# A change to a kernel

A Trainium2 kernel in raw Bass. Each change is traced through the code before it is run; then its result is given, and at the end why.

## The inputs

From the reference program:

~~~python
D_MODEL = 1024
BATCH = 1
SEQ = 256
DEPTH = 2
N_MIXERS = 2
N_META = 16
GDN_HEADS = 8
GDN_HEAD_DIM = 128
GDN_WIDTH = GDN_HEADS * GDN_HEAD_DIM
GDN_CONV = 4
CHUNK = 64
META_PAD = (-N_META) % CHUNK
SC_WIDTH = D_MODEL
SC_CONV = 3
D_FF = 2816
FFN_CONV = 3
N_LAYERS_A = (DEPTH + 1) // 2
N_LAYERS_B = DEPTH // 2
ALPHA = (2.0 * DEPTH) ** 0.25
BETA_INIT = (8.0 * DEPTH) ** -0.25
LN_EPS = 1e-5
RMS_EPS = 1e-6
L2_EPS = 1e-6
Q_BLOCK = 128
P_DIM = 256
MLA_HEADS = 8
MLA_NOPE = 64
MLA_ROPE = 32
MLA_V = 64
Q_LORA = 256
KV_LORA = 256
ROPE_BASE = 10000.0
SB_HEADS = 8
SB_DIM = 64
FOX_HEADS = 16
FOX_DIM = 64
D_FF_2 = ((-(-8 * D_MODEL // 3)) + 255) // 256 * 256
DEEPNORM_ALPHA = (2.0 * DEPTH) ** 0.25
DEEPNORM_BETA = (8.0 * DEPTH) ** -0.25
N_EVEN = (DEPTH + 1) // 2
N_ODD = DEPTH // 2
IN_A = Q_LORA + KV_LORA + MLA_ROPE
IN_B = 3 * SB_HEADS * SB_DIM
IN_C = 3 * FOX_HEADS * FOX_DIM + FOX_HEADS
MIX_A = MLA_HEADS * MLA_V + SB_HEADS * SB_DIM
def setup_inputs(seed=0):
    out = dict(first_inputs(seed))
    for name, value in second_inputs(seed + 1).items():
        if name != "x":
            out[name + "_2"] = value
    return out
def setup_inputs(seed=0):
    import zlib
    import numpy as np
    out = dict(_drawn_inputs(seed))
    spreads = {}
    factors = {'a_norm': 8.0, 'a_q_norm_2': 8.0, 'a_kv_norm_2': 8.0, 'ple_b_gate_2': 8.0}
    for name, (base, spread) in spreads.items():
        noise = np.random.default_rng([zlib.crc32(name.encode()), seed]).standard_normal(out[name].shape)
        drawn = base * np.exp(spread * noise) if base else spread * noise
        out[name] = __import__('jax').numpy.asarray(drawn.astype(out[name].dtype))
    for name, factor in factors.items():
        out[name] = (out[name] * factor).astype(out[name].dtype)
    return out
~~~

## The kernel

This version passes the check below. Parts that the changes do not touch are left out, as marked.

~~~python
from contextlib import ExitStack
import numpy as np
import concourse.bass as bass
from concourse import mybir
F32 = mybir.dt.float32
F32R = mybir.dt.float32r
ALU = mybir.AluOpType
ACT = mybir.ActivationFunctionType
AX = mybir.AxisListType.X
P = 128
D = 1024
KT = D // P
SEQ, META = 256, 16
L = SEQ + META
FF = 2816
FT = FF // P
# ... lines 17 to 21 left out
RING = 4
N_MIX, N_FFN0, N_B, N_FFN1 = SEQ + 6, SEQ + 4, SEQ + 2, SEQ
# ... lines 24 to 28 left out
U = {}
NU = 0
for _n, _c in _SIZES:
    U[_n] = NU
# ... lines 33 to 38 left out
for _n, _c in _PARAMS:
# ... lines 40 to 54 left out
DOWN_ORDER = [4, 5, 6, 7, 0, 1, 2, 3]
ROWS = ["a_out", "down0", "b_out", "down1", "m_out", "down2", "f_out", "down3"]
ROW_UNITS = [dict(_SIZES)[_n] for _n in ROWS]
ROW_BASE = {}
_at = 0
for _n, _c in zip(ROWS, ROW_UNITS):
    for _j in range(_c):
        ROW_BASE[U[_n] + _j] = _at + _j
    _at += _c
NEXT = ["up0", "b_in", "up1", "m_in", "up2", "gate0", "up3", "gate1"]
# ... lines 65 to 68 left out
X_SETS = ["h0", "gdn", "ln0", "ln1", "b", "ln2", "ln3", "x3", "att", "ln4", "ln5", "ple", "fox", "ln6", "ln7"]
X_HI_BEFORE, X_LO_BEFORE = {}, {}
# ... lines 71 to 77 stand in the diff
    names = ["gates", "decay1", "decay2", "decay3", "decay4", "mean", "ss_k", "rk"]
# ... lines 79 to 98 left out
def build(nc, w, h0, par, ca, cb, cs, pin, out):
    with ExitStack() as ctx:
        sems = {}
        def S(name):
            if name not in sems:
                sems[name] = ctx.enter_context(nc.semaphore(name))
            return sems[name]
        def sb(name, shape, dt=F32, where=ctx):
            return where.enter_context(nc.sbuf_tensor(name, shape, dt))
        raw = sb("raw", [P, RING, D])
        w_hi = sb("w_hi", [P, RING, D], F32R)
        w_lo = sb("w_lo", [P, RING, D], F32R)
        h = sb("h", [P, KT, L])
        r = sb("r", [P, KT, L])
        sq = sb("sq", [P, KT, L])
        x_hi = sb("x_hi", [P, KT, L], F32R)
        x_lo = sb("x_lo", [P, KT, L], F32R)
# ... lines 116 to 127 left out
        bank = [ctx.enter_context(nc.psum_tensor(f"bank{i}", [P, 512], F32)) for i in range(8)]
        acc, misc = bank[:4], bank[4:]
# ... lines 130 to 173 left out
        cv = sb("cv", [P, 2, N_MIX])
# ... lines 175 to 184 stand in the diff
        mask_r = sb("mask_r", [P, 2, P], F32R)
        stat = sb("stat", [P, 2, 3, 2])
        with ExitStack() as ffn:
            a_hi = sb("a_hi", [P, FT, N_FFN0], F32R, where=ffn)
# ... lines 189 to 194 stand in the diff
            c_hi = sb("c_hi", [P, 4, SEQ], F32R, where=att)
# ... lines 196 to 204 left out
        with ExitStack() as fox:
# ... lines 206 to 213 stand in the diff
            return (prob, probT)[j // 2][:, j % 2, 0:SEQ]
        def CBv(name, rows=slice(0, P)):
            return con_b[rows, CB[name]:CB[name] + dict(_CONST_B)[name]]
        block = ctx.enter_context(nc.Block())
# ... lines 218 to 223 stand in the diff
            return t.rearrange("p a (b two n) -> p a b two n", two=2, n=1 << lv)[:, :, :, side, :]
# ... lines 225 to 237 left out
        def one_head(base, hd, sign=0):
# ... lines 239 to 243 left out
        def _(sp):
            sp.dma_start(raw[:, 0, :], w[0]).then_inc(S("raw0"), 16)
            for half in range(2):
                sp.dma_start(h[:, 4 * half:4 * half + 4, :], h0[:, 4 * half:4 * half + 4, :]).then_inc(S(f"h0_in{half}"), 16)
# ... lines 248 to 262 left out
        def units(eng, u0, n, body):
            pre = RING if u0 < RING < n else 0
            full = (n - pre) // RING
            full = full if full > 1 else 0
# ... lines 267 to 272 left out
            for b in range(pre + full * RING, n):
# ... lines 274 to 277 left out
        def _(pe):
# ... lines 279 to 282 left out
            def three(o, wh, wl, xh, xl, first, last):
# ... lines 284 to 290 stand in the diff
                    for k in range(KT):
# ... lines 292 to 299 stand in the diff
                units(pe, u0 + (x_set is not None), n - (x_set is not None), body)
            def first_pair(u0, N, x_set, order, released):
                hi, lo = X_HI_BEFORE[x_set], X_LO_BEFORE[x_set]
                for i, k in enumerate(order):
                    c = slice(k * P, k * P + P)
                    for q, u in enumerate((u0, u0 + 1)):
                        if i == 0:
                            pe.wait_ge(S("lo_ready"), u + 1)
                            pe.wait_ge(S("acc_used"), released + q if released < u0 else u0)
                            pe.wait_ge(S("x_hi"), hi + 1)
                        elif q == 0:
                            pe.wait_ge(S("x_hi"), hi + i + 1)
                        o = acc[u % RING][:, 0:N]
                        mm = pe.matmul(o, w_hi[:, u % RING, c], x_hi[:, k, 0:N], start=(i == 0), stop=False)
                        if i == q == 0 and owed[0]:
                            mm.then_inc(S("unit_done"), 1)
                            owed[0] = 0
                        pe.matmul(o, w_lo[:, u % RING, c], x_hi[:, k, 0:N], start=False, stop=False)
                for i, k in enumerate(order):
                    pe.wait_ge(S("x_ready"), lo + i + 1)
                    c = slice(k * P, k * P + P)
                    for u in (u0, u0 + 1):
                        mm = pe.matmul(acc[u % RING][:, 0:N], w_hi[:, u % RING, c], x_lo[:, k, 0:N], start=False, stop=(i == KT - 1))
                        if i == KT - 1:
                            mm.then_inc(S("unit_done"), 1)
# ... lines 325 to 331 left out
            def mean_of_h(c, N):
                pe.wait_ge(S("h_sum"), c + 1)
                pe.matmul(misc[3][:, 0:N], C("ones"), hs[:, 0:N], start=True, stop=True).then_inc(S("h_mean"), 1)
            def row_stage(n, N, operand):
                u0, nk = U[ROWS[n]], ROW_UNITS[n]
                def parts(u, s, k, m):
                    c = slice(m * P, m * P + P)
                    xh, xl = operand(k, N)
                    return bank[m][:, 0:N], w_hi[:, s % RING, c], w_lo[:, s % RING, c], xh, xl
                def ready(u, k):
                    pe.wait_ge(S("lo_ready"), u + 1)
                    if nk == FT:
# ... lines 344 to 365 stand in the diff
                    mm = three(*parts(u0 + nk - 2, u0 + nk - 2, nk - 2, m), False, False)
                    if j == KT - 1:
                        mm.then_inc(S("unit_done"), 1)
                    three(*parts(u0 + nk - 1, u0 + nk - 1, nk - 1, m), False, True).then_inc(S("bank_done"), 1)
                owed[0] = 1
            def hidden(k, N):
# ... lines 372 to 377 stand in the diff
                mean_of_h(n + 1, N)
                panels(u0 + 24, 2 * FT - 24, N + 2)
                pe.wait_ge(S("hm_set"), n + 2)
            panels(U["ba"], 1, L, "h0")
# ... lines 382 to 610 left out
            row_stage(0, N_MIX, tile_of_x)
            ups(0, U["up0"], N_MIX)
            row_stage(1, N_FFN0, hidden)
            after_norm(1, U["b_in"], N_FFN0)
            panels(U["b_in"] + 2, 10, N_FFN0 + 2)
# ... lines 616 to 622 stand in the diff
                n = tiles // 2
                for j in range(n):
                    s = u0 + j
                    slot = s % RING
                    pe.wait_ge(S("lo_ready"), s + 1)
                    for i in range(2):
                        for kk in range(2):
                            k = 2 * j + kk
                            wc = slice(kk * 512, kk * 512 + 512)
                            tk = slice(i * P, i * P + P)
                            o = banks[i][:, 0:512]
                            f, l = k == 0, k == tiles - 1
                            pe.matmul(o, xh[:, k, tk], w_hi[:, slot, wc], start=f, stop=False)
                            pe.matmul(o, xl[:, k, tk], w_hi[:, slot, wc], start=False, stop=False)
                            mm = pe.matmul(o, xh[:, k, tk], w_lo[:, slot, wc], start=False, stop=l)
                    mm.then_inc(S("unit_done"), 1)
            def four(u, xh, xl, banks):
                slot = u % RING
# ... lines 641 to 686 left out
            def softmax_heads(n, base, scores, v):
                def score(hd):
                    if base + hd >= 2:
                        pe.wait_ge(S("sm_max"), base + hd - 1)
                    scores(hd).then_inc(S("sm_scores"), 1)
                def turn(hd):
                    g = base + hd
# ... lines 694 to 700 left out
                def times_v(hd):
                    g = base + hd
# ... lines 703 to 708 stand in the diff
                    pe.matmul(ob[rows, 0:256], v(0, hd), pT[:, 0:256], start=True, stop=False)
# ... lines 710 to 720 left out
            pe.wait_ge(S("acc_used"), U["m_out"])
# ... lines 722 to 765 left out
            row_stage(4, SEQ, tile_of_x)
            def ffn_and_ple(i, n, up, dn, proj, gate):
                ups(n - 1, up, SEQ)
                row_stage(n, SEQ, hidden)
                pe.wait_ge(S("p_split"), 1)
                pe.wait_ge(S("acc_used"), dn + 2)
                four(proj, p_hi[:, i], p_lo[:, i], proj_out(gate, 0))
                pe.wait_ge(S("acc_used"), dn + 4)
                four(proj + 1, p_hi[:, i], p_lo[:, i], proj_out(gate, 1))
                first_pair(gate, SEQ + 2, f"ln{n}", LAST_ORDER[n], dn + 5)
                variance(n, SEQ)
# ... lines 777 to 792 stand in the diff
            ffn_and_ple(1, 7, U["up3"], U["down3"], U["proj1"], U["gate1"])
        @block.scalar
        def _(act):
            A = nc.scalar.activation
            def loaded(u, s):
                slot = s % RING
                act.wait_ge(S(f"raw{slot}"), (u - slot) * 4 + 16 if not isinstance(u, int) else 16 * (u // RING + 1))
                return slot
            def row_mean(u, s):
                if s in ROW_BASE:
                    slot = loaded(u, s)
                    if ROW_BASE[s]:
                        act.wait_ge(S("w_mean"), u + (ROW_BASE[s] - s))
                    A(unused[:, :], raw[:, slot, :], ACT.Identity, scale=-1.0 / D, accum_out=negmean[:, slot:slot + 1]).then_inc(S("w_mean"), 1)
            def split(u, s):
                if s >= NU:
                    return
                slot = loaded(u, s)
                if s >= RING:
                    act.wait_ge(S("unit_done"), u - (RING - 1))
                if s in ROW_BASE:
                    act.wait_ge(S("w_mean"), u + (ROW_BASE[s] - s + 1))
                    A(w_hi[:, slot, :], raw[:, slot, :], ACT.Identity, bias=negmean[:, slot:slot + 1]).then_inc(S("hi_ready"), 1)
                else:
                    A(w_hi[:, slot, :], raw[:, slot, :], ACT.Copy).then_inc(S("hi_ready"), 1)
            def ahead(u, s):
                split(u + RING, s + RING)
                row_mean(u + (RING + 1), s + RING + 1)
            def layer_norm(n, N):
                u0, nk = U[ROWS[n]], ROW_UNITS[n]
                full = (nk - 8) // RING
# ... lines 824 to 851 left out
            def mean_read(c, N):
                act.wait_ge(S("h_mean"), c)
                A(hm[:, 0:N], misc[3][:, 0:N], ACT.Copy, scale=1.0 / D).then_inc(S("hm_set"), 1)
            x_hi_n = [0]
# ... lines 856 to 986 left out
            def up_phase(u0, N, conv):
                base = ups[0] * FT
                cbase = sum(up_conv[:ups[0]]) * FT
                def pair(u, s, j):
                    par = (s - u0) // 2 % 2
                    jb = j + base
                    M = N
                    act.wait_ge(S("unit_done"), u + 1)
                    ahead(u, s)
                    act.wait_ge(S("ffn_tu"), jb + 1)
                    if conv is not None:
                        M = N - 2
                        A(cv[:, par, 0:M], tu[:, par, 0:M], ACT.Copy, scale=par_col(conv, j * 3)).then_inc(S("ffn_tap0"), 1)
                        act.wait_ge(S("ffn_taps"), j + (cbase + 1))
                        A(sl[:, par, 0:M], cv[:, par, 0:M], ACT.Silu, bias=wbs[:, par:par + 1]).then_inc(S("ffn_silu"), 1)
                    else:
                        A(sl[:, par, 0:M], tu[:, par, 0:M], ACT.Silu, bias=tu[:, par, N:N + 1]).then_inc(S("ffn_silu"), 1)
                    act.wait_ge(S("unit_done"), u + 2)
                    ahead(u + 1, s + 1)
                    act.wait_ge(S("ffn_product"), jb + 1)
                    A(at(a_hi, j, slice(0, M)), av[:, par, 0:M], ACT.Copy).then_inc(S("a_hi"), 1)
# ... lines 1008 to 1013 left out
                with act.Fori(0, 3) as i:
                    for b in range(2):
                        pair(i * RING + (u0 + 24 + 2 * b), u0 + 24 + 2 * b, i * 2 + (12 + b))
                for j in range(18, FT):
                    pair(u0 + 2 * j, u0 + 2 * j, j)
# ... lines 1019 to 1022 left out
            def b_tile(u, s, j):
# ... lines 1024 to 1026 left out
                A(av[:, 0, 0:N_FFN0], tu[:, 0, 0:N_FFN0], ACT.Identity, bias=tu[:, 0, N_FFN0:N_FFN0 + 1]).then_inc(S("b_c"), 1)
# ... lines 1028 to 1044 stand in the diff
            act.wait_ge(S("con_b_in"), 16)
# ... lines 1046 to 1048 left out
            A(p_hi[:, :, :, :], p_raw[:, :, :, :], ACT.Copy).then_inc(S("p_hi"), 1)
            deviation(3, SEQ)
            for j in range(5):
                u = U["m_in"] + j
                act.wait_ge(S("unit_done"), u + 1)
                ahead(u, u)
                if j < 4:
                    act.wait_ge(S("acc_used"), u + 1)
                    A(sq[:, j, 0:SEQ], smx[:, j, 0:SEQ], ACT.Square, bias=smx[:, j, SEQ:SEQ + 1]).then_inc(S("c_sq"), 1)
            for k in range(KT):
                act.wait_ge(S("ln_scaled"), k + 1)
                A(x_hi[:, k, 0:SEQ], r[:, k, 0:SEQ], ACT.Identity, bias=par_col("ln_b3", k)).then_inc(S("x_hi"), 1)
# ... lines 1061 to 1156 left out
                    o_high(hd // 2 - 1, 4, 8 + hd - 1)
# ... lines 1158 to 1163 stand in the diff
                up_phase(up, SEQ, None)
                layer_norm(n, SEQ)
                for j in range(2):
                    u = proj + j
                    act.wait_ge(S("unit_done"), u + 1)
                    if i == 1 and j == 0:
                        act.wait_ge(S("ple_h"), KT)
                    for m in range(4):
                        a = A(pp[:, 4 * j + m, :], proj_out(gate, j)[m], ACT.Copy)
# ... lines 1173 to 1175 left out
                for m in range(KT):
                    u = gate + m
                    act.wait_ge(S("unit_done"), u + 1)
# ... lines 1179 to 1192 stand in the diff
            ahead(u, u)
            for j in range(16):
                u = U["f_qk"] + j
                act.wait_ge(S("unit_done"), u + 1)
                o, g = acc[u % RING], 2 * (j % 8)
# ... lines 1198 to 1200 left out
                else:
                    A(k_f[0:64, g, :], o[0:64, 0:SEQ], ACT.Copy)
                    A(k_f[64:128, g + 1, :], o[64:128, 0:SEQ], ACT.Copy).then_inc(S("f_hi"), 1)
# ... lines 1204 to 1210 stand in the diff
            A(fl[0:16, 1, :], fl[0:16, 1, :], ACT.Exp, scale=-1.0).then_inc(S("f_act"), 1)
            act.wait_ge(S("f_act"), 2)
# ... lines 1213 to 1218 stand in the diff
                for j in range(4):
# ... lines 1220 to 1227 stand in the diff
            ffn_and_ple(1, 7, U["up3"], U["down3"], U["proj1"], U["gate1"])
        @block.vector
        def _(dve):
            V = nc.vector
            x_hi_n = [0]
# ... lines 1233 to 1237 left out
            def split(u, s):
                if s >= NU:
                    return
                slot = s % RING
                dve.wait_ge(S("hi_ready"), u + 1)
                if s in ROW_BASE:
                    V.scalar_tensor_tensor(out=w_lo[:, slot, :], in0=raw[:, slot, :], scalar=negmean[:, slot:slot + 1], in1=w_hi[:, slot, :].bitcast(F32), op0=ALU.add, op1=ALU.subtract).then_inc(S("lo_ready"), 1)
                else:
                    V.tensor_tensor(w_lo[:, slot, :], raw[:, slot, :], w_hi[:, slot, :].bitcast(F32), ALU.subtract).then_inc(S("lo_ready"), 1)
            def ahead(u, s):
                split(u + RING - 1, s + RING - 1)
            def x_low(src, N, step):
                for k in range(0, KT, step):
                    x_hi_n[0] += 1
                    dve.wait_ge(S("x_hi"), x_hi_n[0] + 0)
                    a = V.tensor_tensor(x_lo[:, k:k + step, 0:N], src[:, k:k + step, 0:N], x_hi[:, k:k + step, 0:N].bitcast(F32), ALU.subtract)
                    a.then_inc(S("x_ready"), step)
            def layer_norm(n, N, off):
                u0, nk = U[ROWS[n]], ROW_UNITS[n]
                full = (nk - 6) // RING
# ... lines 1258 to 1270 left out
                V.tensor_tensor(x_lo[:, :, N:N + 1], prm[:, g0:g0 + 8].unsqueeze(2), x_hi[:, :, N:N + 1].bitcast(F32), ALU.subtract)
                def low(j):
                    m = LAST_ORDER[n][j]
                    dve.wait_ge(S("x_hi"), x_hi_n[0] + j + 1)
                    V.scalar_tensor_tensor(out=x_lo[:, m, 0:N], in0=r[:, m, 0:N], scalar=par_col(f"ln_g{n}", m), in1=x_hi[:, m, 0:N].bitcast(F32), op0=ALU.mult, op1=ALU.subtract).then_inc(S("x_ready"), 1)
                for j, m in enumerate(LAST_ORDER[n]):
                    dve.wait_ge(S("bank_done"), KT * n + j + 1)
                    V.scalar_tensor_tensor(out=r[:, m, 0:N], in0=h[:, m, off:off + N], scalar=ALPHA, in1=bank[m][:, 0:N], op0=ALU.mult, op1=ALU.add
                                           ).then_inc(S("acc_used"), 1 if j < KT - 1 else nk - KT + 1)
                    if j >= 1:
                        low(j - 1)
# ... lines 1282 to 1287 stand in the diff
                V.memset(rstd[:, N:N + 1], 1.0).then_inc(S("ln_rstd"), 1)
                dve.wait_ge(S("ln_rstd"), n + 1)
            def times_rstd(o, u, s, N):
                dve.wait_ge(S("unit_done"), u + 1)
                return V.tensor_tensor(o[:, 0:N + 1], acc[s % RING][:, 0:N + 1], rstd[:, 0:N + 1], ALU.mult)
# ... lines 1293 to 1322 left out
                dve.sem_inc(S("acc_used"), 1)
# ... lines 1324 to 1327 left out
            dve.sem_inc(S("acc_used"), 1)
# ... lines 1329 to 1533 left out
            for i in range(2):
                x_hi_n[0] += 4
                dve.wait_ge(S("x_hi"), x_hi_n[0])
                V.tensor_tensor(x_lo[:, 4 * i:4 * i + 4, PART[1]], r[:, 4 * i:4 * i + 4, PART[1]], x_hi[:, 4 * i:4 * i + 4, PART[1]].bitcast(F32), ALU.subtract).then_inc(S("x_ready"), 4)
            ups = [0]
            def up_phase(u0, N, conv):
                base = ups[0] * FT
                cbase = sum(up_conv[:ups[0]]) * FT
                def pair(u, s, j):
                    par = (s - u0) // 2 % 2
                    M = N - 2 if conv is not None else N
                    t, gate = tu[:, par, :], tg[:, par, :]
                    times_rstd(t, u, s, N).then_inc(S("ffn_tu"), 1)
                    dve.wait_ge(S("ffn_tu"), j + (base + 1))
                    dve.sem_inc(S("acc_used"), 1)
                    if conv is not None:
# ... lines 1550 to 1561 stand in the diff
                    dve.wait_ge(S("ffn_tg"), j + (base + 1))
                    dve.sem_inc(S("acc_used"), 1)
                    dve.wait_ge(S("ffn_silu"), j + (base + 1))
# ... lines 1565 to 1585 stand in the diff
                V.scalar_tensor_tensor(out=c, in0=tg[:, 0, 0:N], scalar=tg[:, 0, N:N + 1], in1=av[:, 0, 0:N], op0=ALU.add, op1=ALU.mult).then_inc(S("b_cx"), 1)
                dve.wait_ge(S("b_cx"), j + 1)
                link(V.tensor_scalar(y, c[:, 0:N_B], par_col("b_conv", j * 3), None, ALU.mult))
# ... lines 1589 to 1594 stand in the diff
                V.scalar_tensor_tensor(out=r[:, j, 0:N_B], in0=tg[:, 1, 2:N], scalar=tg[:, 1, N:N + 1], in1=y, op0=ALU.add, op1=ALU.mult).then_inc(S("b_done"), 1)
                ahead(u + 2, s + 2)
# ... lines 1597 to 1604 stand in the diff
            dve.wait_ge(S("p_hi"), 1)
            V.tensor_tensor(p_lo[:, :, :, :], p_raw[:, :, :, :], p_hi[:, :, :, :].bitcast(F32), ALU.subtract).then_inc(S("p_split"), 1)
# ... lines 1607 to 1619 left out
            dve.wait_ge(S("x_ready"), X_LO_BEFORE["x3"])
            for j in range(5):
                u = U["m_in"] + j
                if j < 4:
                    times_rstd(smx[:, j, :], u, u, SEQ).then_inc(S("acc_used"), 1)
                    for k in (2 * j, 2 * j + 1):
                        V.scalar_tensor_tensor(out=r[:, k, 0:SEQ], in0=r[:, k, 0:SEQ], scalar=par_col("ln_g3", k), in1=rstd[:, 0:SEQ], op0=ALU.mult, op1=ALU.mult).then_inc(S("ln_scaled"), 1)
                else:
# ... lines 1628 to 1631 left out
                    dve.wait_ge(S("rope_in"), 1)
                    rope(rope_t[rope_rows, 0, :], sl[:, 1, :]).then_inc(S("rope_in"), 1)
                    dve.wait_ge(S("rope_in"), 2)
                    V.tensor_copy(k_m[rope_rows, :, :], rope_t[rope_rows, 0, :].unsqueeze(1).to_broadcast([32, 8, SEQ])).then_inc(S("k_rope"), 1)
                ahead(u, u)
            for k in range(KT):
                x_hi_n[0] += 1
                dve.wait_ge(S("x_hi"), x_hi_n[0])
                V.scalar_tensor_tensor(out=x_lo[:, k, 0:SEQ], in0=r[:, k, 0:SEQ], scalar=par_col("ln_b3", k), in1=x_hi[:, k, 0:SEQ].bitcast(F32), op0=ALU.add, op1=ALU.subtract).then_inc(S("x_ready"), 1)
            for j in range(2):
# ... lines 1642 to 1644 left out
                for m in range(2):
                    c = 2 * j + m
                    V.scalar_tensor_tensor(out=normed(c), in0=smx[:, c, 0:SEQ], scalar=smx[:, c, SEQ:SEQ + 1], in1=sd, op0=ALU.add, op1=ALU.mult).then_inc(S("c_normed"), 1)
            for j in range(8):
                u = U["m_sbqk"] + j
                o, g = acc[u % RING], 2 * (j % 4)
# ... lines 1651 to 1658 left out
                V.scalar_tensor_tensor(out=lo[odd, g + 1, :], in0=o[64:128, 0:SEQ], scalar=c, in1=hi[64:128, g + 1, :].bitcast(F32), op0=ALU.mult, op1=ALU.subtract).then_inc(S("acc_used"), 1)
# ... lines 1660 to 1673 left out
                dve.sem_inc(S("acc_used"), 1)
# ... lines 1675 to 1701 left out
            def o_low(m, ob):
                x_hi_n[0] += 1
                dve.wait_ge(S("x_hi"), x_hi_n[0])
                V.tensor_tensor(x_lo[:, ob + m, 0:SEQ], acc[m % 4][:, 0:SEQ], x_hi[:, ob + m, 0:SEQ].bitcast(F32), ALU.subtract).then_inc(S("o_split"), 1)
            softmax_heads(8, 0, 96.0 ** -0.5, CBv("mla_mask"), 0)
            for hd in range(8):
# ... lines 1708 to 1710 left out
                V.scalar_tensor_tensor(out=prob[:, hd % 2, :], in0=misc[hd % 4][:, 0:384], scalar=0.0, in1=smx[:, hd % 4, :], op0=ALU.max, op1=ALU.add).then_inc(S("sb_rem"), 1)
# ... lines 1712 to 1715 left out
            dve.sem_inc(S("x_ready"), KT)
            layer_norm(4, SEQ, 0)
            def ffn_and_ple(i, n, up, dn, proj, gate):
                up_phase(up, SEQ, None)
# ... lines 1720 to 1725 stand in the diff
                    t, g = tu[:, m % 2, :], sl[:, m % 2, 0:SEQ]
                    dve.wait_ge(S("acc_used"), u)
# ... lines 1728 to 1741 stand in the diff
                o, g = acc[u % RING], 2 * (j % 8)
# ... lines 1743 to 1749 left out
                V.scalar_tensor_tensor(out=lo[even, g, :], in0=o[0:64, 0:SEQ], scalar=c, in1=hi[0:64, g, :].bitcast(F32), op0=ALU.mult, op1=ALU.subtract)
                V.scalar_tensor_tensor(out=lo[odd, g + 1, :], in0=o[64:128, 0:SEQ], scalar=c, in1=hi[64:128, g + 1, :].bitcast(F32), op0=ALU.mult, op1=ALU.subtract).then_inc(S("acc_used"), 1)
# ... lines 1752 to 1757 left out
            for j in range(8):
                ahead(U["f_v"] + j, U["f_v"] + j)
                if j == 4:
                    dve.wait_ge(S("dn_hi"), 1)
                    V.tensor_tensor(dn[32:48, :], fl[0:16, 4, :], dn[0:16, :].bitcast(F32), ALU.subtract).then_inc(S("dn_ready"), 1)
            softmax_heads(16, 8, 1.0, CBv("fox_mask"), 0)
            dve.wait_ge(S("o_split"), 16)
            dve.sem_inc(S("x_ready"), KT)
# ... lines 1766 to 1768 left out
        def _(pool):
            pool.sem_inc(S("a_ready"), 2)
            G = nc.gpsimd
# ... lines 1772 to 1788 left out
            def add_up(c, j, N):
                if j:
                    pool.wait_ge(S("h_added"), 7 * c + j)
                a = G.tensor_tensor(hs[:, 0:N], (hs if j else h[:, 0])[:, 0:N], h[:, j + 1, 0:N], ALU.add)
                a.then_inc(S("h_added"), 1)
                if j == KT - 2:
                    pool.wait_ge(S("h_added"), 7 * c + 7)
                    pool.sem_inc(S("h_sum"), 1)
            def centre(c, j, N):
                if j == 0:
                    pool.wait_ge(S("hm_set"), c + 1)
                G.tensor_tensor(h[:, j, 0:N], h[:, j, 0:N], hm[:, 0:N], ALU.subtract).then_inc(S("h_centred"), 1)
            def centre_all(c, N):
                for j in range(KT - 1):
                    add_up(c, j, N)
                for j in range(KT):
                    centre(c, j, N)
            def low_parts(i, n, N, M):
                for j in range(FT):
# ... lines 1808 to 1810 left out
                    if j == KT // 2:
# ... lines 1812 to 1819 stand in the diff
                pool.wait_ge(S(f"h0_in{half}"), 16)
            for j in range(KT - 1):
                add_up(0, j, L)
            pool.wait_ge(S("con_in"), 16)
            pool.wait_ge(S("con_g_in"), 16)
            G.tensor_copy(masks[:, 0, :], C("ident"))
            G.tensor_copy(masks[:, 1, :], C("causal"))
            G.tensor_copy(pick[:, :], C("pick"))
            G.tensor_copy(masks[:, 2, :], C("meta")).then_inc(S("masks_set"), 1)
            for j in range(HEADS_A):
                pool.wait_ge(S("kqv_silu"), j + 1)
                G.tensor_tensor(sq[:, j, :], kqv[:, j, :], kqv[:, j, :], ALU.mult).then_inc(S("k_squared"), 1)
            def pack(i, j0):
                G.tensor_copy(packed[:, i, :].rearrange("p (a n) -> p a n", a=8), kqv[:, j0:j0 + 8, CHUNK[0]]).then_inc(S("packed"), 1)
            pack(0, 0)
            was_read(pool, "ss_k")
            def square_q(j):
                pool.wait_ge(S("kqv_silu"), 8 + j + 1)
                G.tensor_tensor(sq[:, j, :], kqv[:, 8 + j, :], kqv[:, 8 + j, :], ALU.mult).then_inc(S("q_squared"), 1)
# ... lines 1839 to 1862 left out
            G.memset(q_sl[:, :, :].bitcast(F32), 0.0).then_inc(S("q_sl_zero"), 1)
            for k in range(KT):
                pool.wait_ge(S("ln_scaled"), k + 1)
                G.tensor_scalar(h[:, k, 0:SEQ], r[:, k, 0:SEQ], par_col("ln_b3", k), None, ALU.add).then_inc(S("ln_h"), 1)
            pool.wait_ge(S("ln_h"), KT * 4)
            centre_all(4, SEQ)
            for n in range(2):
                squares(4 + 2 * n, SEQ)
                low_parts(2 + n, 4 + 2 * n, SEQ, SEQ)
                squares(5 + 2 * n, SEQ)
# ... lines 1873 to 1879 stand in the diff
                        add_up(6, j, SEQ)
                    pool.wait_ge(S("x_ready"), X_LO_BEFORE["ple"] + KT)
                    for j in range(KT):
                        centre(6, j, SEQ)
def _constants():
# ... lines 1885 to 1888 left out
    full = f
# ... lines 1890 to 1923 left out
    for hd in range(16):
# ... lines 1925 to 1928 left out
def _stream(v):
# ... lines 1930 to 1934 left out
    def panels(name, m, first=0, step=1):
        for j in range(m.shape[1] // P):
            panel(U[name] + first + step * j, m[:, j * P:j * P + P])
# ... lines 1938 to 2016 left out
def kernel(**inputs):
# ... lines 2018 to 2020 left out
    tokens = np.concatenate([v["meta"], v["x"][0]], 0)
# ... lines 2022 to 2037 left out
~~~

## The check

Each version is built for the chip and then run in the instruction-level simulator with its race detector on. The run must end, and the outputs must be finite and agree with the reference within bounds. A version can fail by a data race, a semaphore race, a deadlock, NaN or inf, wrong values, a read of memory that it has not written, or a refusal by the build. The simulator fills memory that was never written with NaN and refuses most reads of bytes that still belong to an earlier tile.

## Change 1, to the kernel above

~~~diff
--- before.py
+++ after.py
@@ -71,7 +71,7 @@
 _hi = _lo = 0
 for _n in X_SETS:
     X_HI_BEFORE[_n], X_LO_BEFORE[_n] = _hi, _lo
-    _hi += 4 if _n in ("h0", "b", "ple") else 8
+    _hi += 4 if _n == "h0" else 8
     _lo += 8
 LEVELS = (4, 5, 6)
 def _bank_uses():
@@ -175,10 +175,10 @@
         sl = sb("sl", [P, 2, N_MIX])
         av = sb("av", [P, 2, N_MIX])
         con_b = sb("con_b", [P, NCB])
-        p_raw = sb("p_raw", [P, 2, 2, SEQ])
         p_hi = sb("p_hi", [P, 2, 2, SEQ], F32R)
         p_lo = sb("p_lo", [P, 2, 2, SEQ], F32R)
         smx = sb("smx", [P, 4, 384])
+        p_raw = smx[:, :, :].rearrange("p a n -> p (a n)")[:, 0:1024].rearrange("p (i k n) -> p i k n", i=2, k=2)
         prob = sb("prob", [P, 2, 384])
         probT = sb("probT", [P, 2, 384])
         sel_r = sb("sel_r", [P, 16 * P], F32R)
@@ -189,6 +189,9 @@
             a_lo = sb("a_lo", [P, FT, N_FFN0], F32R, where=ffn)
             tu = sb("tu", [P, 2, L], where=ffn)
             tg = sb("tg", [P, 2, L], where=ffn)
+        with ExitStack() as mix:
+            yb_hi = sb("yb_hi", [P, KT, N_B], F32R, where=mix)
+            yb_lo = sb("yb_lo", [P, KT, N_B], F32R, where=mix)
         with ExitStack() as ple:
             pp = sb("pp", [P, KT, SEQ], where=ple)
         with ExitStack() as att:
@@ -206,8 +209,10 @@
             q_f = sb("q_f", [P, 16, SEQ], F32R, where=fox)
             k_f = sb("k_f", [P, 16, SEQ], F32R, where=fox)
             k_fl = sb("k_fl", [P, 16, SEQ], F32R, where=fox)
-            v_f = sb("v_f", [P, 2, 2, 512], where=fox)
             dn = sb("dn", [P, SEQ], F32R, where=fox)
+            yp_hi = sb("yp_hi", [P, KT, SEQ], F32R, where=fox)
+            yp_lo = sb("yp_lo", [P, KT, SEQ], F32R, where=fox)
+            v_f = sq[:, :, :].rearrange("p a n -> p (a n)")[:, 0:2048].rearrange("p (i g n) -> p i g n", i=2, g=2)
         fl = r[:, 0:5, 0:SEQ]
         up_conv = [1, 1, 0, 0]
         def normed(j):
@@ -218,6 +223,9 @@
         def proj_out(gate, j):
             pair = (misc[2], misc[3]) if j == 0 else (acc[(gate + 2) % RING], acc[(gate + 3) % RING])
             return [pair[m // 2][:, (m % 2) * SEQ:(m % 2) * SEQ + SEQ] for m in range(4)]
+        def v_banks(g):
+            first = U["f_v"] + 2 * g
+            return [acc[first % RING], acc[(first + 1) % RING]]
         def blocks(t, lv, side):
             return t.rearrange("p (b two n) -> p b two n", two=2, n=1 << lv)[:, :, side, :]
         def group_blocks(t, lv, side):
@@ -284,7 +292,7 @@
                 pe.matmul(o, wh, xh, start=first, stop=False)
                 pe.matmul(o, wh, xl, start=False, stop=False)
                 return pe.matmul(o, wl, xh, start=False, stop=last)
-            def panels(u0, n, N, x_set=None):
+            def panels(u0, n, N, x_set=None, x=(x_hi, x_lo)):
                 def body(u, s, j, x_before=None):
                     slot = s % RING
                     start_unit(u, s)
@@ -292,8 +300,8 @@
                         if x_before is not None:
                             pe.wait_ge(S("x_ready"), x_before + k + 1)
                         c = slice(k * P, k * P + P)
-                        mm = three(acc[slot][:, 0:N], w_hi[:, slot, c], w_lo[:, slot, c], x_hi[:, k, 0:N],
-                                   x_lo[:, k, 0:N], k == 0, k == KT - 1)
+                        mm = three(acc[slot][:, 0:N], w_hi[:, slot, c], w_lo[:, slot, c], x[0][:, k, 0:N],
+                                   x[1][:, k, 0:N], k == 0, k == KT - 1)
                     mm.then_inc(S("unit_done"), 1)
                 if x_set is not None:
                     body(u0, u0, 0, X_LO_BEFORE[x_set])
@@ -344,22 +352,27 @@
                         pe.wait_ge(S("a_ready"), k + (FT * (n // 2) + 3))
                     else:
                         pe.wait_ge(S("x_ready"), k + (X_LO_BEFORE[("gdn", "b", "att", "fox")[n // 2]] + 1))
-                def one(u, s, k, first):
+                def one(u, s, k):
                     ready(u, k)
                     for m in DOWN_ORDER:
-                        if first and m == 0:
-                            pe.wait_ge(S("acc_used"), u0)
-                        mm = three(*parts(u, s, k, m), first, False)
+                        mm = three(*parts(u, s, k, m), False, False)
                     mm.then_inc(S("unit_done"), 1)
-                for k in range(2):
-                    one(u0 + k, u0 + k, k, k == 0)
-                full = (nk - 6) // RING
+                for k in range(3):
+                    ready(u0 + k, k)
+                    for m in DOWN_ORDER[:4]:
+                        three(*parts(u0 + k, u0 + k, k, m), k == 0, False)
+                pe.wait_ge(S("acc_used"), u0)
+                for k in range(3):
+                    for m in DOWN_ORDER[4:]:
+                        mm = three(*parts(u0 + k, u0 + k, k, m), k == 0, False)
+                    mm.then_inc(S("unit_done"), 1)
+                full = (nk - 7) // RING
                 if full:
                     with pe.Fori(0, full) as i:
                         for b in range(RING):
-                            one(i * RING + (u0 + 2 + b), u0 + 2 + b, i * RING + (2 + b), False)
-                for k in range(2 + RING * full, nk - 2):
-                    one(u0 + k, u0 + k, k, False)
+                            one(i * RING + (u0 + 3 + b), u0 + 3 + b, i * RING + (3 + b))
+                for k in range(3 + RING * full, nk - 2):
+                    one(u0 + k, u0 + k, k)
                 ready(u0 + nk - 2, nk - 2)
                 ready(u0 + nk - 1, nk - 1)
                 for j, m in enumerate(LAST_ORDER[n]):
@@ -372,6 +385,8 @@
                 return at(a_hi, k, slice(0, N)), at(a_lo, k, slice(0, N))
             def tile_of_x(k, N):
                 return x_hi[:, k, 0:N], x_lo[:, k, 0:N]
+            def tile_of_y(k, N):
+                return yb_hi[:, k, 0:N], yb_lo[:, k, 0:N]
             def ups(n, u0, N):
                 after_norm(n, u0, N)
                 panels(u0 + 2, 22, N + 2)
@@ -616,7 +631,7 @@
             mean_of_h(2, N_FFN0)
             panels(U["b_in"] + 12, 12, N_FFN0 + 2)
             pe.wait_ge(S("hm_set"), 3)
-            row_stage(2, N_B, tile_of_x)
+            row_stage(2, N_B, tile_of_y)
             ups(2, U["up1"], N_B)
             row_stage(3, SEQ, hidden)
             def tokens(u0, tiles, xh, xl, banks):
@@ -703,6 +718,8 @@
                     pe.wait_ge(S("sm_turned_copied"), g + 1)
                     rows = slice(64 * (hd % 2), 64 * (hd % 2) + 64)
                     ob = acc[(hd // 2) % 4]
+                    if hd == 0:
+                        pe.wait_ge(S("acc_used"), U["f_out"] if base else U["m_out"])
                     if hd % 2 == 0 and hd >= 8:
                         pe.wait_ge(S("o_split"), o_base[0] + hd // 2 - 3)
                     pT = probT[:, g % 2, :]
@@ -777,16 +794,16 @@
                 pe.wait_ge(S("acc_used"), gate)
                 panels(gate + 2, 6, SEQ + 2)
             ffn_and_ple(0, 5, U["up2"], U["down2"], U["proj0"], U["gate0"])
-            panels(U["f_f"], 1, SEQ, "ple")
-            panels(U["f_qk"], 16, SEQ)
-            mean_of_h(6, SEQ)
+            panels(U["f_f"], 1, SEQ, "ple", (yp_hi, yp_lo))
+            panels(U["f_qk"], 16, SEQ, None, (yp_hi, yp_lo))
             for g in range(2):
-                pe.wait_ge(S("acc_used"), U["f_v"] + 4 * g)
-                tokens(U["f_v"] + 4 * g, KT, x_hi, x_lo, acc)
+                pe.wait_ge(S("acc_used"), U["f_v"] + 2 * g - 2)
+                tokens(U["f_v"] + 4 * g, KT, yp_hi, yp_lo, v_banks(g))
+                if g == 0:
+                    mean_of_h(6, SEQ)
             pe.wait_ge(S("dn_ready"), 1)
             pe.wait_ge(S("sel_set"), 1)
             pe.wait_ge(S("hm_set"), 7)
-            pe.wait_ge(S("acc_used"), U["f_out"])
             o_base[0] = 8
             softmax_heads(16, 8, scores_fox, lambda i, hd: v_f[:, i, hd // 8, (hd % 8) * 64:(hd % 8) * 64 + 64])
             row_stage(6, SEQ, tile_of_x)
@@ -1028,17 +1045,20 @@
                 ahead(u, s)
                 act.wait_ge(S("unit_done"), u + 2)
                 ahead(u + 1, s + 1)
+                if j:
+                    yb_high(j - 1)
                 act.wait_ge(S("unit_done"), u + 3)
                 ahead(u + 2, s + 2)
+            def yb_high(k):
+                act.wait_ge(S("b_done"), k + 1)
+                A(yb_hi[:, k, 0:N_B], r[:, k, 0:N_B], ACT.Copy).then_inc(S("x_hi"), 1)
             deviation(1, N_FFN0)
             for q in range(8):
                 b_tile(U["b_in"] + 3 * q, U["b_in"] + 3 * q, q)
                 if q == 4:
                     mean_read(2, N_FFN0)
-            act.wait_ge(S("b_done"), 8)
-            for k in range(4):
-                A(x_hi[:, 2 * k:2 * k + 2, 0:N_B], r[:, 2 * k:2 * k + 2, 0:N_B], ACT.Copy).then_inc(S("x_hi"), 1)
-            x_hi_n[0] += 4
+            yb_high(7)
+            x_hi_n[0] += 8
             layer_norm(2, N_B)
             up_phase(U["up1"], N_B, "f_conv1")
             layer_norm(3, SEQ)
@@ -1158,6 +1178,9 @@
             o_high(3, 4, 16)
             x_hi_n[0] += 8
             layer_norm(4, SEQ)
+            def y_copy(k):
+                act.wait_ge(S("ple_h"), k + 1)
+                A(yp_hi[:, k, 0:SEQ], h[:, k, 0:SEQ], ACT.Copy).then_inc(S("x_hi"), 1)
             def ffn_and_ple(i, n, up, dn, proj, gate):
                 if i == 0:
                     A(sel_r[:, :].rearrange("p (a n) -> p a n", a=16), CBv("sel").unsqueeze(2).to_broadcast([P, 16, P]), ACT.Copy).then_inc(S("sel_set"), 1)
@@ -1179,14 +1202,14 @@
                     if m >= 2:
                         act.wait_ge(S("ple_h"), KT * i + m - 1)
                     ahead(u, u)
+                    if i == 0 and m >= 2:
+                        y_copy(m - 2)
                     act.wait_ge(S("gate_t"), KT * i + m + 1)
                     A(sl[:, m % 2, 0:SEQ], tu[:, m % 2, 0:SEQ], ACT.Sigmoid, bias=wbs[:, m % 2:m % 2 + 1]).then_inc(S("gate_s"), 1)
             ffn_and_ple(0, 5, U["up2"], U["down2"], U["proj0"], U["gate0"])
-            act.wait_ge(S("ple_h"), KT)
-            act.wait_ge(S("unit_done"), U["gate0"] + 8)
-            for k in range(4):
-                A(x_hi[:, 2 * k:2 * k + 2, 0:SEQ], h[:, 2 * k:2 * k + 2, 0:SEQ], ACT.Copy).then_inc(S("x_hi"), 1)
-            x_hi_n[0] += 4
+            for k in range(KT - 2, KT):
+                y_copy(k)
+            x_hi_n[0] += KT
             u = U["f_f"]
             act.wait_ge(S("unit_done"), u + 1)
             A(fl[0:16, 0, :], acc[u % RING][0:16, 0:SEQ], ACT.Identity, bias=prm[0:16, PC["b_f"]:PC["b_f"] + 1]).then_inc(S("acc_used"), 1)
@@ -1204,7 +1227,6 @@
                     A(k_f[64:128, g, :], o[0:64, 0:SEQ], ACT.Copy)
                     A(k_f[0:64, g + 1, :], o[64:128, 0:SEQ], ACT.Copy).then_inc(S("f_read"), 1)
                 ahead(u, u)
-            mean_read(6, SEQ)
             act.wait_ge(S("acc_used"), U["f_f"] + 1)
             A(fl[0:16, 1, :], fl[0:16, 0, :], ACT.Abs).then_inc(S("f_act"), 1)
             act.wait_ge(S("f_act"), 1)
@@ -1213,6 +1235,7 @@
             A(fl[0:16, 1, :], fl[0:16, 1, :], ACT.Ln, bias=1.0).then_inc(S("f_act"), 1)
             for g in range(2):
                 if g == 1:
+                    mean_read(6, SEQ)
                     act.wait_ge(S("dcum"), 1)
                     act.wait_ge(S("fox_zero"), 1)
                     A(dn[0:16, :], fl[0:16, 4, :], ACT.Copy).then_inc(S("dn_hi"), 1)
@@ -1220,8 +1243,9 @@
                     u = U["f_v"] + 4 * g + j
                     act.wait_ge(S("unit_done"), u + 1)
                     ahead(u, u)
-                A(v_f[:, 0, g, :], acc[0][:, :], ACT.Copy).then_inc(S("acc_used"), 2)
-                A(v_f[:, 1, g, :], acc[1][:, :], ACT.Copy).then_inc(S("acc_used"), 2)
+                act.wait_ge(S("acc_used"), U["f_v"] + 4 * g)
+                for half in range(2):
+                    A(v_f[:, half, g, :], v_banks(g)[half][:, :], ACT.Copy).then_inc(S("acc_used"), 2)
             softmax_heads(16, 8, 0)
             x_hi_n[0] += 8
             layer_norm(6, SEQ)
@@ -1282,6 +1306,8 @@
                 low(KT - 1)
                 x_hi_n[0] += KT
                 ahead(u0 + nk - 1, u0 + nk - 1)
+                if n not in (5, 7):
+                    ahead(u0 + nk, u0 + nk)
             def one_over(n, N):
                 dve.wait_ge(S("ln_std"), n + 1)
                 V.reciprocal(rstd[:, 0:N], std[:, 0, 0:N])
@@ -1550,12 +1576,13 @@
                         c = cv[:, par, 0:M]
                         total = fsum[:, bass.ds(j + ups[0] * FT, 1)] if not isinstance(j, int) else fsum[:, j + ups[0] * FT:j + ups[0] * FT + 1]
                         V.tensor_tensor(wbs[:, par:par + 1], t[:, N:N + 1], total, ALU.mult)
-                        ahead(u, s)
+                        if s > u0:
+                            ahead(u, s)
                         dve.wait_ge(S("ffn_tap0"), j + (cbase + 1))
                         V.scalar_tensor_tensor(out=c, in0=t[:, 1:N - 1], scalar=par_col(conv, j * 3 + 1), in1=c, op0=ALU.mult, op1=ALU.add).then_inc(S("ffn_tap1"), 1)
                         dve.wait_ge(S("ffn_tap1"), j + (cbase + 1))
                         V.scalar_tensor_tensor(out=c, in0=t[:, 2:N], scalar=par_col(conv, j * 3 + 2), in1=c, op0=ALU.mult, op1=ALU.add).then_inc(S("ffn_taps"), 1)
-                    else:
+                    elif s > u0:
                         ahead(u, s)
                     ahead(u + 1, s + 1)
                     times_rstd(gate, u + 1, s + 1, N).then_inc(S("ffn_tg"), 1)
@@ -1565,21 +1592,28 @@
                     dve.wait_ge(S("a_ready"), j + (base + 1))
                     V.scalar_tensor_tensor(out=av[:, par, 0:M], in0=gate[:, N - M:N], scalar=gate[:, N:N + 1], in1=sl[:, par, 0:M], op0=ALU.add, op1=ALU.mult).then_inc(S("ffn_product"), 1)
                 one_over(2 * ups[0], N)
-                with dve.Fori(0, 9) as i:
+                for j in range(2):
+                    pair(u0 + 2 * j, u0 + 2 * j, j)
+                with dve.Fori(0, 8) as i:
                     for b in range(2):
-                        pair(i * RING + (u0 + 2 * b), u0 + 2 * b, i * 2 + b)
+                        pair(i * RING + (u0 + 4 + 2 * b), u0 + 4 + 2 * b, i * 2 + (2 + b))
                 for j in range(18, FT):
                     pair(u0 + 2 * j, u0 + 2 * j, j)
                 ups[0] += 1
             layer_norm(0, N_MIX, OFF_MIX)
             up_phase(U["up0"], N_MIX, "f_conv0")
             layer_norm(1, N_FFN0, 2)
+            def y_low(k):
+                x_hi_n[0] += 1
+                dve.wait_ge(S("x_hi"), x_hi_n[0])
+                V.tensor_tensor(yb_lo[:, k, 0:N_B], r[:, k, 0:N_B], yb_hi[:, k, 0:N_B].bitcast(F32), ALU.subtract).then_inc(S("x_ready"), 1)
             def b_tile(u, s, j):
                 c, y, N = cv[:, 0, 0:N_FFN0], cv[:, 1, 0:N_B], N_FFN0
                 times_rstd(tu[:, 0, :], u, s, N).then_inc(S("b_tc"), 1)
                 dve.wait_ge(S("b_tc"), j + 1)
                 dve.sem_inc(S("acc_used"), 1)
-                ahead(u, s)
+                if j:
+                    ahead(u, s)
                 link(times_rstd(tg[:, 0, :], u + 1, s + 1, N))
                 dve.sem_inc(S("acc_used"), 1)
                 dve.wait_ge(S("b_c"), j + 1)
@@ -1589,6 +1623,8 @@
                 for n in (1, 2):
                     link(V.scalar_tensor_tensor(out=y, in0=c[:, n:n + N_B], scalar=par_col("b_conv", j * 3 + n), in1=y, op0=ALU.mult, op1=ALU.add))
                 ahead(u + 1, s + 1)
+                if j:
+                    y_low(j - 1)
                 link(times_rstd(tg[:, 1, :], u + 2, s + 2, N))
                 dve.sem_inc(S("acc_used"), 1)
                 dve.wait_ge(S("ln_h"), KT + j + 1)
@@ -1597,8 +1633,7 @@
             one_over(1, N_FFN0)
             for q in range(8):
                 b_tile(U["b_in"] + 3 * q, U["b_in"] + 3 * q, q)
-            dve.wait_ge(S("b_done"), 8)
-            x_low(r, N_B, 2)
+            y_low(7)
             layer_norm(2, N_B, 2)
             up_phase(U["up1"], N_B, "f_conv1")
             layer_norm(3, SEQ, 2)
@@ -1720,6 +1755,7 @@
                 layer_norm(n, SEQ, 0)
                 for j in range(2):
                     ahead(proj + j, proj + j)
+                ahead(gate, gate)
                 one_over(n, SEQ)
                 for m in range(KT):
                     u = gate + m
@@ -1728,14 +1764,15 @@
                     times_rstd(t, u, u, SEQ).then_inc(S("acc_used"), 1)
                     dve.wait_ge(S("acc_used"), u + 1)
                     V.tensor_tensor(wbs[:, m % 2:m % 2 + 1], t[:, SEQ:SEQ + 1], par_col(f"ple_b{i}", m), ALU.add).then_inc(S("gate_t"), 1)
-                    ahead(u, u)
+                    if m:
+                        ahead(u, u)
                     dve.wait_ge(S("gate_s"), KT * i + m + 1)
                     dve.wait_ge(S("ln_h"), KT * n + m + 1)
                     link(V.tensor_tensor(g, g, pp[:, m, :], ALU.mult))
                     V.tensor_tensor(h[:, m, 0:SEQ], h[:, m, 0:SEQ], g, ALU.add).then_inc(S("ple_h"), 1)
                 dve.wait_ge(S("ple_h"), KT * (i + 1))
             ffn_and_ple(0, 5, U["up2"], U["down2"], U["proj0"], U["gate0"])
-            x_low(h, SEQ, 2)
+            x_hi_n[0] += KT
             ahead(U["f_f"], U["f_f"])
             for j in range(16):
                 u = U["f_qk"] + j
@@ -1812,8 +1849,8 @@
                         pool.wait_ge(S("ln_h"), KT * (n + 1))
                     pool.wait_ge(S("a_hi"), j + (i * FT + 1))
                     G.tensor_tensor(a_lo[:, j, 0:M], av[:, j % 2, 0:M], a_hi[:, j, 0:M].bitcast(F32), ALU.subtract).then_inc(S("a_ready"), 1)
-                    if KT // 2 <= j < KT // 2 + KT - 1:
-                        add_up(2 * i + 1, j - KT // 2, N)
+                    for a in range(2 * j - KT, min(2 * j - KT + 2, KT - 1)) if KT // 2 <= j < KT else ():
+                        add_up(2 * i + 1, a, N)
                     if 13 <= j < 13 + KT:
                         centre(2 * i + 1, j - 13, N)
             for half in range(2):
@@ -1873,7 +1910,9 @@
                 for k in range(KT):
                     keep(5 + 2 * n, k, SEQ)
                 if n == 0:
-                    pool.wait_ge(S("ple_h"), KT)
+                    for k in range(KT):
+                        pool.wait_ge(S("x_hi"), X_HI_BEFORE["ple"] + k + 1)
+                        G.tensor_tensor(yp_lo[:, k, 0:SEQ], h[:, k, 0:SEQ], yp_hi[:, k, 0:SEQ].bitcast(F32), ALU.subtract).then_inc(S("x_ready"), 1)
                     G.memset(k_fl[:, :, :].bitcast(F32), 0.0)
                     G.memset(dn[:, :].bitcast(F32), 0.0).then_inc(S("fox_zero"), 1)
                     for j in range(KT - 1):
~~~

### Trace

1. Hunks in order.
- X_HI_BEFORE: "b" and "ple" now count 8 `x_hi` steps.
- `p_raw` becomes a view of `smx`.
- `yb_hi`/`yb_lo` are added in a scope that reuses the ffn bytes; `yp_hi`/`yp_lo` are added in fox; `v_f` becomes a view of `sq`.
- `v_banks` and an `x=` argument for `panels` are added.
- `row_stage`: the first three units run banks 4 to 7, then wait `acc_used`, then run banks 0 to 3.
- `row_stage(2)` reads `yb`.
- `times_v` gains an `acc_used` wait at head 0; the fox path loses its earlier one and `mean_of_h(6)` moves.
- Scalar: `yb_high`, `y_copy`, `mean_read(6)` and the `v_f` copies change.
- Vector: `layer_norm` gains `ahead(u0 + nk, u0 + nk)` for n other than 5 and 7; first-trip `ahead` calls are dropped in `up_phase`, `b_tile` and the gate loop; `ahead(gate, gate)` is added; `y_low` replaces `x_low`.
- GpSimd: `add_up` runs two per trip; the pool makes `yp_lo`.

2. Views. `p_raw` takes 1024 of the 1536 floats of `smx`. Vector waits `p_hi`, computes `p_lo`, and only then writes `smx[:, j, :]` in the m_in loop, on its own queue. Any earlier uses of `smx` by that name would lie in left-out lines. `v_f` takes 2048 of the 2176 floats of `sq`. Scalar writes it after f_v's `unit_done`, and the tensor queue reaches f_v only after `variance(5)`, whose wait on `sq_sum` comes after GpSimd's reads of `sq`.

3. Does `yp_hi` touch live ffn bytes during the gate loop? In fox, `q_f`, `k_f` and `k_fl` take 16384 bytes each and `dn` 1024, so `yp_hi` starts at 50176. In ffn, `a_hi` and `a_lo` take 22880 each and `tu`, `tg` 2176 each, ending at 50112. There is no overlap, and `pp` ends at 8192. `yb` spans 16512 bytes inside `a_hi`, which down0 has finished reading by then.

4. `row_stage`: each of three units runs banks 4 to 7 with `k == 0` as start, then waits `acc_used`, then banks 0 to 3. The count 3 + 4*((nk-7)//4) gives 3 for nk = 8 and 15 for nk = 22; the tail runs to nk-2. Three units are held without `unit_done`, and the ring has four slots, so w_hi and w_lo for all three can be present.

5. f_v banks. g = 0 uses slots of f_v and f_v+1, last used by f_v-4 and f_v-3, and waits `acc_used` >= f_v-2. g = 1 uses the other two and waits f_v. Scalar waits f_v before adding 2+2, so the g = 1 wait is met by Vector's releases alone. `mean_of_h(6)` needs only the pool's sums. The wait for f_out before the first times_v covers `v_f`.

6. `yp`: scalar `y_copy(m-2)` waits `ple_h` >= m-1, which Vector reaches after `gate_s` m-1, given one trip earlier. The pool waits `x_hi` and adds `x_ready`, one per k, eight in all; the f_f panel waits each. The counts match 8 and 8.

7. The `ahead` bookkeeping on Vector. `ahead(u, s)` runs `split(u + 3, s + 3)`, and each split adds 1 to `lo_ready`. The tensor queue waits `lo_ready` >= u + 1, so every unit must be split exactly once. Before the change `layer_norm(n)` ended with `ahead(u0 + nk - 1)`, which splits the third unit of the next stage (first+2). The consumer's first trip then split first+3. Now `layer_norm` itself splits first+3 for n in 0, 1, 2, 3, 4, 6. Is the consumer's first call dropped in each case?
- n = 0, 2, 4, 6, followed by up0 to up3: `if s > u0` / `elif s > u0` drops it, and the loop is peeled for j = 0, 1 so only j = 0 drops it.
- n = 1, followed by b_in: `if j:` drops it.
- n = 5, 7: excluded; proj calls, then `ahead(gate, gate)`, with `if m:` dropping m = 0.
- n = 3, followed by m_in by NEXT[3].

8. For n = 3 the m_in loop on Vector reads `for j in range(5): u = U["m_in"] + j`, and after the if/else it has `ahead(u, u)` at loop level for every j. No hunk touches that line. So `layer_norm(3)` runs `ahead(m_in)`, which is split(m_in+3), and trip j = 0 runs split(m_in+3) again. Could the left-out lines before the loop cancel this? They are unaltered, and the earlier kernel was balanced with them, so the total is one too many.

9. Following it by values. After `layer_norm(3)`, `lo_ready` = m_in+4. Trip 0 writes w_lo slot (m_in+3)%4 a second time and sets `lo_ready` to m_in+5. The tensor queue may start unit m_in+3 at `lo_ready` >= m_in+4, which was met by the first split, and reads that w_lo. Vector's second write waits only `hi_ready` >= m_in+4, already reached, and m_in's first `unit_done` inside `times_rstd`. Nothing orders it against the reads of unit m_in+3. Next, unit m_in+4 waits `lo_ready` >= m_in+5, met by the duplicate before split(m_in+4) has written its low part; split(m_in+4) in trip 1 is then unordered with the reads of that unit. Every later unit has the same lead of one.

10. Does a hang come sooner? The count is too high rather than too low, so waits pass early. The added call also waits `hi_ready` for u0+nk+3, which scalar gives after `unit_done` u0+nk. That is the owed increment on the first matmul of `first_pair`, whose weight halves and first x_hi do not depend on Vector's later work. For n = 3 the tensor side of m_in's first panels is left out, but the call stands after Vector's x_lo parts, so no printed cycle appears.

11. Weighing: buffers, banks and `x_hi`/`x_ready` counts close. The duplicate split at m_in is certain on every schedule and leaves `w_lo` written by Vector and read by the tensor engine with no ordering. Stale low halves might also shift values, but the race detector should report the unordered access to `w_lo` first. The expected failure is a data race.

Verdict before the run: it fails with a data race (chance of passing: 8 in 100).

### Result

The version failed with a data race.

~~~text
RaceCondition: Single-core race (core 0)
READ(raw) without proper synchronization with prior op WRITE(raw) that updates raw0 to 864, but this READ only waited on raw0 >= 848. The prior op is SDMA packets on HWDGE queue of SP (qSPDynamicHW) engines 0,1,2,3,4,5,6,7,8,9,10,11,12,13,14,15 (#214 on engine 0).
Prior Instruction I-74 :  SP DMACopy out=[dt.float32@raw_set:[[4096, 128], [1, 1024]], R64[SP_bcreg0_lo:SP_bcreg0_hi]] in=[dt.float32@w_set:R[SP_tmp_72][[1024, 128], [1, 1024]], R64[SP_bcreg0_lo:SP_bcreg0_hi]] queue=qSPDynamicHW mode=Copy oob_is_err=True cce_op=AluOpType.bypass single_packet=False ant_dge_precooked=True  update:S[raw0]+=16
Current Instruction I-12693 : DVE TensorTensor wait:S[hi_ready]>=209 out=[dt.float32r@w_lo_set:[[4096, 128], [1, 1024]]] in=[dt.float32@raw_set:[[4096, 128], [1, 1024]], dt.float32@w_hi_set:[[4096, 128], [1, 1024]]] op=AluOpType.subtract  update:S[lo_ready]++1
~~~

## Trying a fix

Steps 7 to 9 found it. The wait `hi_ready>=209` names unit 208, likely m_in+3; its duplicate split reads `raw` slot 0, which unit 212's load (`raw0` to 864), likely released by the first split, overwrites. Trip 0 must skip `ahead`, as the other consumers' first trips do.

~~~diff
--- before.py
+++ after.py
@@ -1669,5 +1669,6 @@
                     dve.wait_ge(S("rope_in"), 2)
                     V.tensor_copy(k_m[rope_rows, :, :], rope_t[rope_rows, 0, :].unsqueeze(1).to_broadcast([32, 8, SEQ])).then_inc(S("k_rope"), 1)
-                ahead(u, u)
+                if j:
+                    ahead(u, u)
             for k in range(KT):
                 x_hi_n[0] += 1
~~~

With trip 0 skipped, `layer_norm(3)` alone splits m_in+3 and trips 1 to 4 split m_in+4 to m_in+7, so `lo_ready` again counts each unit once. No buffer grows. The early split needs only scalar's high part, released by the owed `unit_done`. The risk is a later fault that this one hid: `yp`, the f_v banks or the views in `smx` and `sq`, whose printed counts close but whose neighbours are partly left out. Chance of passing: 77 in 100.

The patched version passed the check.

The run confirms that the duplicate split was the fault and that no other fault stops this version in the simulator; the patched version was not run on a chip. The patch cures it: one split per unit returns, and `layer_norm(3)` keeps its early one, so no part of the change is given up. By the count, adding 3 to `(5, 7)` would also mend it (not run), but would give up that early split. No hunk was tested alone.

## Why change 1 failed

Rule, from the code: each unit is split once, because every split adds 1 to `lo_ready` and the tensor queue takes that count for a unit number. That the count also releases the slot of `raw` to the next load is inferred from the message: the waits of the SP loads, and the sizes that would fix unit 208 as m_in+3, stand in left-out lines. Before the change `layer_norm(3)` stopped one unit short, so trip 0's `ahead(u, u)` was that unit's first split.

A chip would be exposed too (not run): `w_lo` could become unit 212's raw data minus unit 208's high part, and from then on `lo_ready` runs one ahead, so matmuls can read an unfinished `w_lo`. The Trainium skill's architecture page states that engines synchronise only through semaphores.

The trace in hindsight. Steps 7 and 8 decided it: the consumers were checked one by one, and `m_in` was the one that kept its first `ahead`. Step 9's counts, m_in+4 then m_in+5, recount correctly. Step 11 is false in "the race detector should report the unordered access to `w_lo` first": the reported pair is the SP load into `raw` and the Vector read of it; the trace never followed the load side. Step 8 inferred the balance of the left-out lines from the earlier kernel; the patched version, which changes only that call, supports it. The patched version also passes with the `yb`, `yp`, `v_f`, `p_raw` and `row_stage` edits, so the conclusions of steps 2 to 6 meet no objection in the simulator. Step 6 miscounts in "given one trip earlier": scalar trip t raises `gate_s` to t+1, so the value m-1 comes from trip m-2, two trips before trip m; the conclusion that `y_copy(m-2)` cannot hang is unchanged. Step 5 is too strong in "by Vector's releases alone": Scalar itself adds the `acc_used` count of f_f, but earlier in its own queue than the f_v copies, so the g = 1 wait can still be met. Step 10's concern, a hang from the earlier split, did not arise: the patched version keeps that call and ends.

To carry over. When a look-ahead call moves from a consumer's first trip into a shared producer routine, list every stage that follows that routine and check that each dropped its own first call or is excepted from the new one, since a repeated call both touches its buffers again and puts the ready count one ahead.
